# A change to a kernel

A Trainium2 kernel in Tile for eight cores. Each change is traced through the code before it is run; then its result is given, and at the end why.

## The inputs

From the reference program:

~~~python
D_MODEL = 2048
BATCH = 1
SEQ = 256
DEPTH = 1
CTX_LEN = 256
GRID_W = 64
N_BRANCH = 4
BRANCH_W = D_MODEL // N_BRANCH
GROUP_W = 128
N_GROUPS = BRANCH_W // GROUP_W
N_IN_SLICES = 8
IN_W = N_IN_SLICES * BRANCH_W
POOL_WINDOWS = (2, 4, 8, 16)
CHUNK = 128
CONV_W = 4
LRU_C = 8.0
NA_HEADS = N_GROUPS
NA_HEAD_DIM = GROUP_W
NA_WIN_R = 8
NA_WIN_C = 16
D_FF = -(-(8 * D_MODEL) // (3 * 256)) * 256
EPS = 1e-6
NEG_INF = -1e30
kernel_name = "hybrid_pool_sgu_rglru_natten_gated_merge"
_drawn_inputs = setup_float32
def setup_float32(seed: int = 0) -> dict:
    key = jax.random.key(0)
    ks = jax.random.split(key, 32)
    f32 = jnp.float32
    D = D_MODEL
    def nrm(k, shape, std):
        return jax.random.normal(k, shape, f32) * std
    a_c = jax.random.uniform(ks[21], (DEPTH, 2, BRANCH_W), f32, 0.9, 0.999)
    a_base = a_c ** (1.0 / LRU_C)
    return {
        "x": nrm(ks[0], (BATCH, SEQ, D), 1.0),
        "c": nrm(ks[1], (BATCH, D), 1.0),
        "ctx": nrm(ks[2], (BATCH, CTX_LEN, D), 1.0),
        "c_ctx": nrm(ks[3], (D,), 1.0),
        "w_mod": nrm(ks[4], (DEPTH, D, 6 * D), 0.5 * D ** -0.5),
        "b_mod": nrm(ks[5], (DEPTH, 6 * D), 0.02),
        "g_mix": 1.0 + nrm(ks[6], (DEPTH, D), 0.02),
        "g_ffn": 1.0 + nrm(ks[7], (DEPTH, D), 0.02),
        "g_final": 1.0 + nrm(ks[8], (D,), 0.02),
        "w_in": nrm(ks[9], (DEPTH, D, IN_W), D ** -0.5),
        "w_pool": nrm(ks[10], (DEPTH, N_GROUPS, GROUP_W, GROUP_W), GROUP_W ** -0.5),
        "pool_scale": 1.0 + nrm(ks[11], (DEPTH, BRANCH_W), 0.1),
        "gmlp_ln_g": 1.0 + nrm(ks[12], (DEPTH, BRANCH_W), 0.02),
        "w_sp": nrm(ks[13], (DEPTH, N_GROUPS, CHUNK, CHUNK), CHUNK ** -0.5),
        "b_sp": 1.0 + nrm(ks[14], (DEPTH, N_GROUPS, CHUNK), 0.1),
        "conv_w": nrm(ks[15], (DEPTH, CONV_W, BRANCH_W), CONV_W ** -0.5),
        "conv_b": nrm(ks[16], (DEPTH, BRANCH_W), 0.02),
        "w_rg": nrm(ks[17], (DEPTH, 2, N_GROUPS, GROUP_W, GROUP_W), GROUP_W ** -0.5),
        "b_rg": nrm(ks[18], (DEPTH, 2, BRANCH_W), 0.1),
        "w_ig": nrm(ks[19], (DEPTH, 2, N_GROUPS, GROUP_W, GROUP_W), GROUP_W ** -0.5),
        "b_ig": nrm(ks[20], (DEPTH, 2, BRANCH_W), 0.1),
        "lru_lam": jnp.log(a_base) - jnp.log1p(-a_base),
        "rpb": nrm(ks[22], (DEPTH, NA_HEADS, 2 * NA_WIN_R - 1, 2 * NA_WIN_C - 1), 0.1),
        "w_branch": nrm(ks[23], (DEPTH, N_BRANCH, BRANCH_W, D), BRANCH_W ** -0.5),
        "w_gate": nrm(ks[24], (DEPTH, D, N_BRANCH, D), D ** -0.5),
        "w_out": nrm(ks[25], (DEPTH, D, D), D ** -0.5),
        "w_ffn_gate": nrm(ks[26], (DEPTH, D, D_FF), D ** -0.5),
        "w_ffn_up": nrm(ks[27], (DEPTH, D, D_FF), D ** -0.5),
        "w_ffn_down": nrm(ks[28], (DEPTH, D_FF, D), D_FF ** -0.5),
    }
def setup_float32(seed=0):
    import zlib
    import numpy as np
    out = dict(_drawn_inputs(seed))
    spreads = {}
    factors = {'g_mix': 5.79,
     'g_ffn': 33.597,
     'g_final': 23.021,
     'pool_scale': 14.576,
     'gmlp_ln_g': 67.16,
     'b_sp': 14.015,
     'b_rg': 23.971,
     'b_ig': 20.673,
     'rpb': 200.0,
     'conv_b': 10.387}
    for name, (base, spread) in spreads.items():
        noise = np.random.default_rng([zlib.crc32(name.encode()), seed]).standard_normal(out[name].shape)
        drawn = base * np.exp(spread * noise) if base else spread * noise
        out[name] = __import__('jax').numpy.asarray(drawn.astype(out[name].dtype))
    for name, factor in factors.items():
        out[name] = (out[name] * factor).astype(out[name].dtype)
    return out
def setup_inputs():
    return {k: jnp.asarray(v).astype(jnp.bfloat16) for k, v in setup_float32(0).items()}
~~~

## The kernel

This version passes the check below. Parts that the changes do not touch are left out, as marked.

~~~python
from contextlib import ExitStack
from concourse import mybir
import concourse.bass as bass
AF = mybir.ActivationFunctionType
OP = mybir.AluOpType
BF = mybir.dt.bfloat16
F32 = mybir.dt.float32
ET = mybir.EngineType
AX = ("core_a", "core_b", "hbm")
GX = ("core_a", "core_b")
G8 = [list(range(8))]
EPS = 1e-6
NEG = -1e30
FB = 704
def input_shard_spec():
    return {
        "ctx": (None, AX, None),
        "w_gate": (None, None, None, AX),
        "w_branch": (None, None, None, AX),
        "w_out": (None, None, AX),
        "w_ffn_gate": (None, None, AX),
        "w_ffn_up": (None, None, AX),
# ... lines 23 to 37 left out
def kernel(tc, ins, outs):
    nc = tc.nc
    V, S, PE, PL, SP = nc.vector, nc.scalar, nc.tensor, nc.gpsimd, nc.sync
    es = ExitStack()
    with es:
# ... lines 43 to 46 left out
        def bank(dt=F32):
            return psp.tile([128, 512] if dt == F32 else [128, 1024], dt, name="ps", tag="ps")
        hx = keep.tile([128, 8, 516], BF, name="hx")
        cx = keep.tile([128, 8, 512], BF, name="cx")
        m1g = keep.tile([128, 8, 4, 2], F32, name="m1g")
        m2g = keep.tile([128, 8, 4], F32, name="m2g")
        stg = keep.tile([128, 8, 4], F32, name="stg")
        ag = [keep.tile([128, 8, 6 + h, 128], BF, name=f"ag{h}") for h in range(2)]
# ... lines 55 to 61 left out
        incs = {}
        def send(i, dst, src, a2a=False):
            pat = "R p S f -> S p R f" if a2a else "R p f -> S p R f"
            if len(dst.shape) == 4:
                dst = dst.rearrange("p r a b -> p r (a b)")
            kw = {"rearrange": pat} if a2a else {"repeat": pat}
            incs[i] = (cc.remote_dma_broadcast_einops(dst, src, remote_sem=cc.sems[i], **kw), dst)
        def wait(i):
            inc, dst = incs[i]
            cc.wait_inc(cc.sems[i], inc, acquire=[dst])
# ... lines 72 to 75 left out
        xcn = ring.tile([128, 2, 2048], BF, name="rg", tag="rg")
        xc, xn = xcn[0:64, 0, :], xcn[0:64, 1, :]
        S.dma_start(out=xcn[32:64, 0, :], in_=ins["ctx"][0])
        vr1 = keep.tile([48, 128], BF, name="vr1")
        S.dma_start(out=vr1[0:16, :], in_=rows(ins["c"][0]))
        S.dma_start(out=vr1[16:32, :], in_=rows(ins["c_ctx"][:]))
        S.dma_start(out=vr1[32:48, :], in_=rows(ins["g_mix"][0]))
        ident = keep.tile([128, 128], BF, name="ident")
        PL.memset(ident[:], 0.0)
        PL.affine_select(out=ident[:], in_=ident[:], compare_op=OP.not_equal, fill=1.0, base=0,
                         pattern=[[-1, 128]], channel_multiplier=1)
        epst = keep.tile([128, 1], F32, name="epst")
        V.memset(epst[:], EPS)
        ones = keep.tile([128, 128], BF, name="ones")
        V.memset(ones[:], 1.0)
        tab = keep.tile([128, 3, 8], F32, name="tab")
# ... lines 92 to 96 left out
        cv = keep.tile([128, 3, 1], F32, name="cv")
        V.tensor_copy(cv[:], tab[:, :, bass.ds(pv, 1)])
        hw, hh, fl = cv[:, 0, :], cv[:, 1, :], cv[:, 2, :]
        vr2 = keep.tile([26, 128], BF, name="vr2")
        vr4 = keep.tile([8, 128], BF, name="vr4")
        vr3 = keep.tile([4, 128], BF, name="vr3")
        VC1 = keep.tile([128, 48], F32, name="VC1")
        VC2 = keep.tile([128, 38], F32, name="VC2")
        tiny = keep.tile([128, 2], F32, name="tiny")
        scr = keep.tile([1, 128], BF, name="scr")
        with tc.manual_schedule(engines={ET.PE, ET.SP, ET.Pool, ET.DVE, ET.Activation}):
            nthr = [0]
            def hold(ap):
                i = nthr[0]
                nthr[0] += 1
                SP.dma_start(out=scr[0:1, i * 2:i * 2 + 2], in_=ap[0:1, 0:2])
            hist = []
            def load(out, in_, probe, depth=3):
                if len(hist) >= depth and len(hist) % 2 == 0:
                    hold(hist[-depth])
                SP.dma_start(out=out, in_=in_)
                hist.append(probe)
            wgd = ins["w_gate"][0].rearrange("(k p) n c -> p k n c", p=128)
            gw = [ring.tile([128, 16, 256], BF, name="rg", tag="rg")]
# ... lines 121 to 125 left out
            for i in range(2):
                w = ring.tile([128, 8, 512], BF, name="rg", tag="rg")
# ... lines 128 to 134 left out
            T = st(1) * 1536 + st(2) * 512 + st(4) * 1536 + st(5) * 512 - st(7) * 1024
            offP = nc.s_assert_within(T - st(3) * 1792 - st(6) * 2816 + 1536, 0, 3840, skip_runtime_bounds_check_because=why)
            offQ = nc.s_assert_within(T - st(3) * 2304 - st(6) * 1280 + 768, 0, 3840, skip_runtime_bounds_check_because=why)
            for i, a in ((0, rows(ins["g_ffn"][0])), (16, ins["conv_w"][0]), (20, ins["conv_b"][:, :]),
                         (21, ins["b_rg"][0]), (22, ins["b_ig"][0]), (23, ins["lru_lam"][0]), (24, ins["pool_scale"][:, :]),
                         (25, ins["gmlp_ln_g"][:, :])):
                PL.dma_start(out=vr2[i:i + a.shape[0], :], in_=a)
            S.activation(tiny[:, 0:1], epst[:], AF.Sqrt)
            ss = keep.tile([64, 4], F32, name="ss")
            CUT = 1152
            S.activation(xn[:, 0:CUT], xc[:, 0:CUT], AF.Square, accum_out=ss[:, 0:1])
            V.tensor_tensor_reduce(xn[:, CUT:2048], xc[:, CUT:2048], xc[:, CUT:2048], 1.0, 0.0, OP.mult, OP.add, ss[:, 1:2])
            V.tensor_tensor(ss[:, 2:3], ss[:, 0:1], ss[:, 1:2], op=OP.add)
            S.activation(ss[:, 3:4], ss[:, 2:3], AF.Sqrt, scale=1.0 / 2048, bias=epst[0:64, :])
            V.reciprocal(ss[:, 3:4], ss[:, 3:4])
            for q in range(2):
                V.tensor_scalar(xn[:, q * 1024:q * 1024 + 1024], xc[:, q * 1024:q * 1024 + 1024], ss[:, 3:4], None, op0=OP.mult)
            pst = bank(BF)
            PE.transpose(pst[:, 0:48], vr1[:, :], ident[0:48, 0:48])
            V.tensor_copy(VC1[:], pst[:, 0:48])
            th32 = p1.tile([128, 32], F32, name="th32")
            S.activation(th32[:], VC1[:, 0:32], AF.Tanh, scale=0.5)
            pb = bank(BF)
            for k in range(16):
                PE.transpose(pb[:, k * 64:k * 64 + 64], xn[:, k * 128:k * 128 + 128], ident[0:64, 0:64])
            pbv = pb[:].rearrange("p (k s t) -> p k s t", k=16, s=2)
            xs = p1.tile([128, 16, 32], BF, name="xs", tag="sel")
            cs_ = p1.tile([128, 16, 32], BF, name="cs_", tag="cs")
            V.tensor_copy(xs[:], pbv[:, :, 0, :])
            send(0, hx[:, :, 0:512], xs[:].rearrange("p a b -> p (a b)"))
            sc = keep.tile([128, 2, 16], BF, name="sc")
            V.scalar_tensor_tensor(sc[:].rearrange("p a b -> p (a b)"), th32[:], 1.0, VC1[:, 0:32], op0=OP.add, op1=OP.mult)
            S.activation(tiny[:, 1:2], epst[:], AF.Sqrt)
            hold(xs[0:1, 0, 0:16])
            wf = p1.tile([128, 16, 2, FB], BF, name="wf")
            win_d = ins["w_in"][0].rearrange("(k p) c -> p k c", p=128)
            winw = wf[:].rearrange("p k u c -> p (k u c)")[:, 0:8192].rearrange("p (k c) -> p k c", k=16)
            def load_win(k0, k1):
                for c, off in ((0, offP), (256, offQ)):
                    SP.dma_start(out=winw[:, k0:k1, c:c + 256], in_=win_d[:, k0:k1, bass.ds(off, 256)])
            load_win(0, 4)
            m1 = p1.tile([128, 4, 2], F32, name="m1")
            negI = p1.tile([128, 128], BF, name="negI")
            PL.memset(negI[:], 0.0)
            for b in (-63, -191):
                PL.affine_select(out=negI[:], in_=negI[:], compare_op=OP.not_equal, fill=1.0, base=b,
                                 pattern=[[1, 128]], channel_multiplier=1)
            D = p1.tile([128, 2, 128], F32, name="D", tag="D")
            PL.iota(D[:], pattern=[[128, 2], [-1, 128]], base=0, channel_multiplier=1,
                    allow_small_or_imprecise_dtypes=True)
            tt = p1.tile([128, 128], F32, name="tt", tag="tt")
            PL.iota(tt[:], pattern=[[1, 128]], base=0, channel_multiplier=0, allow_small_or_imprecise_dtypes=True)
            zc = p1.tile([128, 2, 260], BF, name="zc", tag="zc")
            PL.memset(zc[:], 0.0)
            pm = bank()
            pv2 = bank(BF)
# ... lines 191 to 199 left out
            V.scalar_tensor_tensor(m1[:], pm[:, 0:8].rearrange("p (a b) -> p a b", b=2), 0.5,
                                   VC2[:, 34:38].unsqueeze(2).broadcast_to([128, 4, 2]), op0=OP.mult, op1=OP.add)
            send(1, m1g[:].rearrange("p r a b -> p r (a b)"), m1[:].rearrange("p a b -> p (a b)"))
            hold(m1[:].rearrange("p a b -> p (a b)").bitcast(BF))
            load_win(4, 8)
            load_win(8, 12)
            load_win(12, 16)
            xo = p1.tile([128, 2, 256], BF, name="xo", tag="lsum")
            SP.dma_start(out=xo[:], in_=ins["x"][0].rearrange("(t p) d -> p t d", p=128)[:, :, bass.ds(pd * 256, 256)])
            wpool = p1.tile([128, 128], BF, name="wpool")
            wsp = p1.tile([128, 128], BF, name="wsp")
            wrg = p1.tile([128, 128], BF, name="wrg")
            wig = p1.tile([128, 128], BF, name="wig")
            bspb = p1.tile([128, 128], BF, name="bspb")
            biasT = p1.tile([128, 4, 64], BF, name="biasT")
            def load256(view):
                w = ring.tile([128, 16, 256], BF, name="rg", tag="rg")
                for q in range(2):
                    load(w[:, q * 8:q * 8 + 8, :], view[:, q * 8:q * 8 + 8, :], w[0:1, q * 8, 0:16])
                return w
# ... lines 220 to 224 left out
            hT = p1.tile([128, 16, 256], BF, name="hT", tag="hT")
            cT = p1.tile([128, 16, 256], BF, name="cT", tag="cT")
            A1 = p1.tile([128, 2, 16], F32, name="A1")
# ... lines 228 to 230 left out
            def modulate(s, ks):
                src, dst = ((hx, hT), (cx, cT))[s]
                for k in ks:
                    o_ = dst[:, k, :].rearrange("p (r t) -> p r t", r=8)
                    i_ = src[:, :, k * 32:k * 32 + 32]
                    bias = m1g[:, k // 4, k % 4, s:s + 1]
                    if k % 3 == 2 and (s == 0 or k > 8):
                        S.activation(o_, i_, AF.Identity, scale=A1[:, s, k:k + 1], bias=bias)
                    else:
                        V.tensor_scalar(o_, i_, A1[:, s, k:k + 1], bias, op0=OP.mult, op1=OP.add)
            modulate(0, range(16))
            S.copy(cs_[:], pbv[:, :, 1, :])
            send(2, cx[:], cs_[:].rearrange("p a b -> p (a b)"))
            wait(2)
            hold(cs_[0:1, 0, 0:16])
# ... lines 246 to 252 left out
            hoff = p1.tile([128, 3], F32, name="hoff")
# ... lines 254 to 258 left out
            cnt = p1.tile([128, 128], F32, name="cnt", tag="cnt")
            rcn = p1.tile([128, 128], F32, name="rcn", tag="rcn")
            lo = p1.tile([128, 128], F32, name="lo", tag="lo")
# ... lines 262 to 265 left out
            bm = p1.tile([128, 2, 128], F32, name="bm", tag="bm")
            band = p1.tile([128, 2, 128], BF, name="band")
            be = p1.tile([128, 2, 128], F32, name="be", tag="be")
            V.tensor_scalar(bm[:], D[:], hoff[:, 1:2], None, op0=OP.is_ge)
            V.scalar_tensor_tensor(bm[:], D[:], hw, bm[:], op0=OP.is_lt, op1=OP.mult)
            V.scalar_tensor_tensor(be[:], D[:], 0.0, cnt[:].unsqueeze(1).broadcast_to([128, 2, 128]), op0=OP.is_equal, op1=OP.mult)
            V.tensor_tensor(band[:], bm[:], be[:], op=OP.subtract)
            dg = p1.tile([128, 4, 128], BF, name="dg", tag="dg")
            for i in range(4):
                V.tensor_scalar(dg[:, i, :], ident[:], VC2[:, 24 + i:25 + i], None, op0=OP.mult)
            lk = p1.tile([128, 3], F32, name="lk")
            S.activation(lk[:, 0:1], VC2[:, 31:32], AF.Softplus, scale=-1.0)
            V.tensor_scalar(lk[:, 0:1], lk[:, 0:1], -4.0, None, op0=OP.mult)
            V.tensor_scalar(lk[:, 1:3], VC2[:, 29:31], 0.5, None, op0=OP.mult)
# ... lines 280 to 286 left out
            sx = p1.tile([128, 2, 2, 2, 2, 128], BF, name="sx", tag="b4")
# ... lines 288 to 294 left out
            V.tensor_copy(sxv[:, :, 1], sxv[:, :, 0])
            send(3, rx, sx[:].rearrange("p a b h t c -> p (a b h) (t c)"), a2a=True)
            hold(sx[0:1, 1, 1, 1, 1, 0:16])
            gw.append(load256(wgd[:, :, 1, :]))
            gw.append(ring.tile([128, 16, 256], BF, name="rg", tag="rg"))
# ... lines 300 to 306 left out
            st6 = p1.tile([128, 2, 6], F32, name="st6")
            mv = p1.tile([128, 2, 2], F32, name="mv")
# ... lines 309 to 312 left out
            V.reciprocal(mv[:, :, 1], mv[:, :, 1])
            send(15, stg[:], mv[:].rearrange("p a b -> p (a b)"))
            for rr in range(2):
                bt = biasT[rr * 64:rr * 64 + 64]
                PL.affine_select(out=bt[:, :, 0:48], in_=bt[:, :, 0:48], compare_op=OP.is_ge, fill=NEG,
                                 base=-55, pattern=[[0, 4], [1, 48]], channel_multiplier=1)
                PL.affine_select(out=bt[:, :, 16:64], in_=bt[:, :, 16:64], compare_op=OP.is_ge, fill=NEG,
                                 base=54, pattern=[[0, 4], [-1, 48]], channel_multiplier=-1)
            gth = keep.tile([128, 4, 2, 256], BF, name="gth")
            gstate = [0, None]
            def fill(m):
                for _ in range(m):
                    i = gstate[0]
                    if i == 128:
                        return
                    n, cb, k = i // 32, i // 16 % 2, i % 16
                    if k == 0:
                        gstate[1] = bank()
                    PE.matmul(gstate[1][:, 0:256], gw[n][:, k, cb * 128:cb * 128 + 128], hT[:, k, :], start=k == 0, stop=k == 15)
                    if k == 15:
                        S.activation(gth[:, n, cb, :], gstate[1][:, 0:256], AF.Tanh, scale=0.5)
                    gstate[0] += 1
            wait(3)
# ... lines 336 to 343 left out
            sel = p1.tile([128, 3, 2, 128], BF, name="sel", tag="sel")
            hv = p1.tile([128, 3, 128], BF, name="hv")
            uq = p1.tile([128, 256], BF, name="uq", tag="uq")
            cs = p1.tile([128, 3, 2, 128], BF, name="cs", tag="cs")
            stl = p1.tile([128, 2], F32, name="stl")
            sq = p1.tile([128, 2, 2, 2, 2, 128], BF, name="sq", tag="c4")
# ... lines 350 to 352 left out
            V.tensor_copy(sq[:, 1].rearrange("p g h t c -> p (g h t c)"), sq[:, 0].rearrange("p g h t c -> p (g h t c)"))
            send(5, rc, sq[:].rearrange("p x g h t c -> p (x g h) (t c)"), a2a=True)
            V.tensor_copy(sel[:].rearrange("p k t c -> p k (t c)"), rx[:, bass.ds(g3, 3), :])
            wait(5)
# ... lines 357 to 362 left out
            ssw = [ring.tile([128, 8, 512], BF, name="rg", tag="rg") for _ in range(2)]
            def load_ss(k0, k1):
                w = ssw[k0 // 8][:, k0 % 8:k0 % 8 + k1 - k0, :]
                load(w, wmod[:, k0:k1, bass.ds(pd * 512 + 6144, 512)], w[0:1, 0, 0:16])
# ... lines 367 to 374 left out
            kT = p1.tile([128, 512], BF, name="kT", tag="kT")
            qT = p1.tile([128, 128], BF, name="qT")
            zv = p1.tile([128, 512], BF, name="zv", tag="zv")
            wspT = p1.tile([128, 128], BF, name="wspT")
            uT = p1.tile([128, 128], BF, name="uT")
            gl = p1.tile([128, 256], BF, name="gl", tag="gl")
            glh = p1.tile([128, 2, 256], BF, name="glh")
            lg = p1.tile([128, 256], BF, name="lg", tag="lg")
            gq = p1.tile([128, 256], F32, name="gq")
            nmx = p1.tile([128, 3], F32, name="nmx")
            pr = p1.tile([128, 512], BF, name="pr", tag="pr")
            prT = p1.tile([128, 4, 128], BF, name="prT", tag="prT")
            ys = p1.tile([128, 640], BF, name="ys", tag="ys")
            sg = p1.tile([128, 128], F32, name="sg", tag="tt")
            po = p1.tile([128, 128], BF, name="po")
            lrA = p1.tile([128, 4, 512], F32, name="lrA", tag="cT")
            lrB = p1.tile([128, 4, 512], F32, name="lrB", tag="lrB")
            thr, thi, t2, aa = (lrA[:, i, :] for i in range(4))
            av, sqt, hf, hbk = (lrB[:, i, :] for i in range(4))
            X, C = slice(256, 512), slice(0, 256)
            def conv(s, w):
                for i in range(4):
                    PE.matmul(pz[:, w], dg[:, i, :], zc[:, s, i:i + 256], start=i == 0, stop=i == 3)
                S.activation(zv[:, w], pz[:, w], AF.Identity, bias=VC2[:, 28:29])
            def lru_gates(w):
                PE.matmul(pR[:, w], wrg[:], zv[:, w], start=True, stop=True)
                PE.matmul(pI[:, w], wig[:], zv[:, w], start=True, stop=True)
                S.activation(thr[:, w], pR[:, w], AF.Tanh, scale=0.5, bias=lk[:, 1:2])
                S.activation(av[:, w], thr[:, w], AF.Exp, scale=lk[:, 0:1], bias=lk[:, 0:1])
                S.activation(t2[:, w], thr[:, w], AF.Tanh, scale=lk[:, 0:1], bias=lk[:, 0:1])
                S.activation(thi[:, w], pI[:, w], AF.Tanh, scale=0.5, bias=lk[:, 2:3])
            def lru_v(w):
                V.tensor_tensor(aa[:, w], av[:, w], av[:, w], op=OP.mult)
                V.scalar_tensor_tensor(aa[:, w], aa[:, w], 1.0, t2[:, w], op0=OP.add, op1=OP.mult)
# ... lines 409 to 451 left out
            V.scalar_tensor_tensor(thi[:, X], thi[:, X], 1.0, zv[:, X], op0=OP.add, op1=OP.mult)
            V.tensor_reduce(nmx[:, 0:1], pS[:], axis=mybir.AxisListType.X, op=OP.max, negate=True)
            lru_gates(C)
            V.tensor_scalar(gq[:], gq[:], 0.044715, 1.0, op0=OP.mult, op1=OP.add)
            V.tensor_tensor(gq[:], gq[:], lg[:], op=OP.mult)
            lru_v(C)
            S.activation(pr[:], pS[:], AF.Exp, bias=nmx[:, 0:1], accum_out=nmx[:, 1:2])
            S.activation(gq[:], gq[:], AF.Tanh, scale=0.7978845608028654)
            V.scalar_tensor_tensor(thi[:, C], thi[:, C], 1.0, zv[:, C], op0=OP.add, op1=OP.mult)
            for w in (C, X):
                S.activation(sqt[:, w], aa[:, w], AF.Sqrt, scale=-1.0)
            V.reciprocal(nmx[:, 2:3], nmx[:, 1:2])
            V.tensor_scalar(pr[:], pr[:], nmx[:, 2:3], None, op0=OP.mult)
# ... lines 465 to 476 left out
            S.copy(prT[:].rearrange("p a b -> p (a b)"), pP[:, 0:512])
            S.activation(ys[:, 256:384], pY[:, 128:256], AF.Copy, scale=VC2[:, 32:33])
            V.scalar_tensor_tensor(thi[:, C], thi[:, C], 0.5, sqt[:, C], op0=OP.mult, op1=OP.mult)
            V.tensor_tensor_scan(hbk[:, 0:256][:, ::-1], av[:, 0:256][:, ::-1], thi[:, 0:256][:, ::-1], 0.0, op0=OP.mult, op1=OP.add)
            V.scalar_tensor_tensor(thi[:, X], thi[:, X], 0.5, sqt[:, X], op0=OP.mult, op1=OP.mult)
            V.tensor_tensor_scan(hbk[:, 256:512][:, ::-1], av[:, 256:512][:, ::-1], thi[:, 256:512][:, ::-1], hbk[:, 0:1], op0=OP.mult, op1=OP.add)
            PL.tensor_tensor(hbk[:, X], hbk[:, X], glh[:, 1, :], op=OP.mult)
            V.tensor_tensor_scan(hf, av, thi, 0.0, op0=OP.mult, op1=OP.add)
            fill(28)
# ... lines 486 to 490 left out
            V.tensor_tensor(ys[:, 384:640], hf[:, X], hbk[:, X], op=OP.add)
            send(4, yg, ys[:])
            fgd = ins["w_ffn_gate"][0].rearrange("(k p) c -> p k c", p=128)
            fud = ins["w_ffn_up"][0].rearrange("(k p) c -> p k c", p=128)
            wfl = [((0, 256), u, k0, k1) for u, k0, k1 in ((0, 0, 4), (0, 4, 8), (1, 0, 8), (0, 8, 16), (1, 8, 16))]
            wfl += [((256, 704), u, q * 8, q * 8 + 8) for q in range(2) for u in range(2)]
            def load_wf(n, free=True):
                for _ in range(n):
                    (c0, c1), u, k0, k1 = wfl.pop(0)
                    o_, i_ = wf[:, k0:k1, u, c0:c1], (fgd, fud)[u][:, k0:k1, c0:c1]
                    if free:
                        SP.dma_start(out=o_, in_=i_)
                    else:
                        load(o_, i_, wf[0:1, k0, u, c0:c0 + 16])
# ... lines 505 to 507 left out
            wo = ring.tile([128, 16, 256], BF, name="rg", tag="rg")
            def load_wo(k0, k1):
                load(wo[:, k0:k1, :], ins["w_out"][0].rearrange("(k p) c -> p k c", p=128)[:, k0:k1, :], wo[0:1, k0, 0:16])
            load_wo(0, 8)
            fill(128)
            xoT = keep.tile([128, 2, 256], BF, name="xoT")
# ... lines 514 to 518 left out
            lsum = p1.tile([128, 4, 256], BF, name="lsum", tag="lsum")
            ygv = yg.rearrange("p (g d) f -> p g d f", d=2)
            gfb = keep.tile([128, 256], BF, name="gfb")
            SP.dma_start(out=gfb[:], in_=ins["g_final"][bass.ds(pd * 256, 256)].partition_broadcast(128))
            def merge(h):
                prod = p1.tile([128, 2, 2, 2, 128], F32, name="prod", tag="b4")
                md = p1.tile([128, 2, 128], BF, name="md", tag=f"md{h}")
# ... lines 526 to 532 left out
                                o_ = n % 2 * 256 + cb * 128
                                PE.matmul(pmm[:, o_:o_ + 128], wb[:, n * 4 + g, cb * 128:cb * 128 + 128], mov,
                                          start=g == 0, stop=g == 3)
                    V.scalar_tensor_tensor(prod[:, i].rearrange("p n c t -> p (n c) t"),
                                           gth[:, 2 * i:2 * i + 2, :, h * 128:h * 128 + 128].rearrange("p n c t -> p (n c) t"), 1.0,
                                           pmm[:].rearrange("p (m t) -> p m t", m=4), op0=OP.add, op1=OP.mult)
                    V.tensor_tensor(prod[:, i, 0], prod[:, i, 0], prod[:, i, 1], op=OP.add)
                V.tensor_tensor(md[:], prod[:, 0, 0], prod[:, 1, 0], op=OP.add)
                send(6 + h, mgg[h], md[:].rearrange("p a b -> p (a b)"))
                hold(md[0:1, 0, 0:16])
                if h == 0:
                    load_wo(8, 16)
                else:
                    load_wf(2)
            pm2 = bank()
            def mod2(ks):
                for k in ks:
                    for j in range(4):
                        PE.matmul(pm2[:, j:j + 1], ssw[k // 8][:, k % 8, j * 128:j * 128 + 128], sc[:, 0, k:k + 1],
                                  start=k == 0 and j == 0, stop=k == 15 and j == 3)
            mod2(range(15))
            pv4 = bank(BF)
            PE.transpose(pv4[:, 0:8], vr4[:, :], ident[0:8, 0:8])
            V.tensor_copy(VC2[:, 16:24], pv4[:, 0:8])
            wait(4)
            V.tensor_tensor(lsum[:], ygv[:, :, 0, 384:640], ygv[:, :, 1, 384:640], op=OP.add)
            merge(0)
            merge(1)
            mod2(range(15, 16))
            m2 = p1.tile([128, 4], F32, name="m2")
            V.scalar_tensor_tensor(m2[:], pm2[:, 0:4], 0.5, VC2[:, 16:20], op0=OP.mult, op1=OP.add)
            send(8, m2g[:], m2[:])
            pm1b = bank()
            for j in range(2):
                for k in range(16):
                    PE.matmul(pm1b[:, j:j + 1], g1w[:, k, j * 128:j * 128 + 128], sc[:, 0, k:k + 1], start=k == 0, stop=k == 15)
            gt1 = p1.tile([128, 2], F32, name="gt1")
            V.scalar_tensor_tensor(gt1[:], pm1b[:, 0:2], 0.5, VC2[:, 20:22], op0=OP.mult, op1=OP.add)
            V.tensor_scalar(gt1[:], gt1[:], 0.5, None, op0=OP.mult)
            wm = bank()
            for _ in range(8):
                PE.matmul(wm[:], ident[:], wb[:, 0:2, :].rearrange("p a b -> p (a b)"), start=True, stop=True)
            xm = [p1.tile([128, 2, 128], BF, name=f"xm{h}") for h in range(2)]
            def outproj(h):
                pq = bank()
                for q in range(2):
                    for cb in range(2):
                        for kb in range(q * 8, q * 8 + 8):
                            PE.matmul(pq[:, cb * 128:cb * 128 + 128], wo[:, kb, cb * 128:cb * 128 + 128],
                                      mgg[h][:, kb // 2, kb % 2, :], start=kb == 0 and cb == 0, stop=kb == 15 and cb == 1)
                for cb in range(2):
                    V.scalar_tensor_tensor(xm[h][:, cb, :], pq[:, cb * 128:cb * 128 + 128], gt1[:, cb:cb + 1],
                                           xoT[:, cb, h * 128:h * 128 + 128], op0=OP.mult, op1=OP.add)
                send(9 + h, xg[h], xm[h][:].rearrange("p a b -> p (a b)"))
                hold(xm[h][0:1, 1, 0:16])
                load_wf(1)
            wait(6)
            wait(7)
            outproj(0)
            outproj(1)
            for i in (8, 9, 10):
                wait(i)
            m2f = m2g[:].rearrange("p a b -> p (a b)")
            A2 = p1.tile([128, 16], F32, name="A2")
            V.scalar_tensor_tensor(A2[:], m2f[:, 16:32], 1.0, VC2[:, 0:16], op0=OP.add, op1=OP.mult)
            load_wf(5, False)
            wdt = [ring.tile([128, 16, 256], BF, name="rg", tag="rg") for _ in range(3)]
            g2w = ring.tile([128, 16, 256], BF, name="rg", tag="rg")
            wd5 = p1.tile([128, 4, 256], BF, name="wd5")
            fdd = ins["w_ffn_down"][0].rearrange("(r f) c -> r f c", f=FB)
            def load_g2(q):
                load(g2w[:, q * 8:q * 8 + 8, :], wmod[:, q * 8:q * 8 + 8, bass.ds(pd * 256 + 10240, 256)], g2w[0:1, q * 8, 0:16], 4)
            for r in range(8):
                i, o = divmod(r, 3)
                if r >= 6:
                    load_g2(r - 6)
                load(wdt[i][:, o * 5:o * 5 + 5, :], fdd[r, 0:640, :].rearrange("(j p) c -> p j c", p=128), wdt[i][0:1, o * 5, 0:16], 4)
            for e in range(2):
                SP.dma_start(out=wd5[e * 64:e * 64 + 64], in_=fdd[:, 640:704, :].rearrange("(r e) p c -> p r e c", e=2)[:, :, e, :])
            wft = p1.tile([128, 16, 2, 64], BF, name="wft", tag="hT")
            bgu = p1.tile([128, 12], F32, name="bgu")
            act = [p1.tile([128, 6, 128], BF, name=f"act{h}", tag=("lsum", "ys")[h]) for h in range(2)]
            xA = [p1.tile([128, 16, 130], BF, name=f"xA{h}", tag=t) for h, t in ((0, "lrB"), (1, "cT"))]
            rB = [p1.tile([128, 128], F32, name=f"rB{h}", tag=("tt", "cnt")[h]) for h in range(2)]
            sqr = [None, None]
            def ffn_in(h):
                V.tensor_copy(xA[h][:, :, 128:129], m2f[:, 0:16].unsqueeze(2))
                for k in range(16):
                    V.tensor_scalar(xA[h][:, k, 0:128], xg[h][:, k // 2, k % 2, :], A2[:, k:k + 1], None, op0=OP.mult)
                sqr[h] = p1.tile([128, 8, 256], BF, name="sqr", tag=("c4", "b4")[h])
                S.activation(sqr[h][:], xg[h].rearrange("p r a b -> p r (a b)"), AF.Square)
                PL.tensor_tensor(sqr[h][:, 0:4], sqr[h][:, 0:4], sqr[h][:, 4:8], op=OP.add)
            pjk = {}
            def ffn_pair(j0, h, kh):
                if kh == 0:
                    for j in (j0, j0 + 1):
                        pjk[h, j] = bank()
                for u in range(2):
                    for k in range(kh * 8, kh * 8 + 8):
                        for j in (j0, j0 + 1):
                            PE.matmul(pjk[h, j][:, u * 256:u * 256 + 129], wf[:, k, u, j * 128:j * 128 + 128], xA[h][:, k, 0:129],
                                      start=k == 0 and u == 0, stop=k == 15 and u == 1)
            def ffn_four(h, kh):
                if kh == 0:
                    pjk[h, 4] = bank()
                for u in range(2):
                    for k in range(kh * 8, kh * 8 + 8):
                        PE.matmul(pjk[h, 4][:, u * 256:u * 256 + 129], wf[:, k, u, 512:640], xA[h][:, k, 0:129],
                                  start=k == 0 and u == 0, stop=k == 15 and u == 1)
            def row_scale(g):
                pr2 = bank()
                for k in range(8):
                    PE.matmul(pr2[:, 0:128], ones[:], sqr[g][:, k // 2, k % 2 * 128:k % 2 * 128 + 128], start=k == 0, stop=k == 7)
                S.activation(rB[g][:], pr2[:, 0:128], AF.Sqrt, scale=1.0 / 2048, bias=epst[:])
                V.reciprocal(rB[g][:], rB[g][:])
            def ffn_up(h, js):
                for j in js:
                    pp = pjk[h, j] if j < 5 else bank()
                    if j == 4:
                        ffn_four(h, 1)
                    if j == 5:
                        for k in range(16):
                            PE.matmul(pp[:, 0:129], wft[:, k].rearrange("p u c -> p (u c)"), xA[h][:, k, 0:129],
                                      start=k == 0, stop=k == 15)
                    t1 = p1.tile([128, 2, 128], F32, name="t1", tag=("D", "bm")[j % 2])
                    s1 = p1.tile([128, 128], F32, name="s1", tag=("rcn", "lo")[j % 2])
                    if j < 5:
                        ppv = pp[:].rearrange("p (u t) -> p u t", u=2)
                        if h == 0:
                            V.tensor_copy(bgu[:, 2 * j:2 * j + 2], ppv[:, :, 128])
                        V.tensor_tensor(t1[:], ppv[:, :, 0:128], rB[h][:].unsqueeze(1).broadcast_to([128, 2, 128]), op=OP.mult)
                        S.activation(s1[:], t1[:, 0], AF.Silu, bias=bgu[:, 2 * j:2 * j + 1])
                        V.scalar_tensor_tensor(act[h][:, j, :], t1[:, 1], bgu[:, 2 * j + 1:2 * j + 2], s1[:], op0=OP.add, op1=OP.mult)
                    else:
                        for u in range(2):
                            ps_ = slice(u * 64, u * 64 + 64)
                            if h == 0:
                                V.tensor_copy(bgu[0:64, 10 + u:11 + u], pp[ps_, 128:129])
                            V.tensor_tensor(t1[0:64, u], pp[ps_, 0:128], rB[h][ps_], op=OP.mult)
                        S.activation(s1[0:64], t1[0:64, 0], AF.Silu, bias=bgu[0:64, 10:11])
                        V.scalar_tensor_tensor(s1[0:64], t1[0:64, 1], bgu[0:64, 11:12], s1[0:64], op0=OP.add, op1=OP.mult)
                        V.tensor_scalar(act[h][0:64, 5, :], s1[0:64], hoff[0:64, 2:3], None, op0=OP.mult)
                        V.tensor_scalar(act[h][64:128, 5, :], s1[0:64], hh[0:64], None, op0=OP.mult)
            gate = p1.tile([1, 2, 2], BF, name="gate")
            xmt, gtb = [], p1.tile([128, 256], F32, name="gtb", tag="zc")
            def residual_rows(h):
                pt = bank(BF)
                for cb in range(2):
                    PE.transpose(pt[:, cb * 128:cb * 128 + 128], xm[h][:, cb, :], ident[:])
                t = p1.tile([128, 256], BF, name="xmt", tag=("gl", "lg")[h])
                S.copy(t[:], pt[:, 0:256])
                xmt.append(t)
            ffn_in(0)
            ffn_in(1)
            ffn_pair(0, 0, 0)
            ffn_pair(0, 1, 0)
            row_scale(0)
            def send_act(i, h, q):
                send(i, ag[h][:, :, q * 2:q * 2 + 2, :], act[h][:, q * 2:q * 2 + 2, :].rearrange("p a b -> p (a b)"))
                wait(i)
            def gt2_mm(pm3, ks):
                for k in ks:
                    for j in range(2):
                        PE.matmul(pm3[:, j:j + 1], g2w[:, k, j * 128:j * 128 + 128], sc[:, 0, k:k + 1],
                                  start=k == 0 and j == 0, stop=k == 15 and j == 1)
            def gt2_rows(pm3):
                g2c = p1.tile([128, 2], F32, name="g2c")
                gt2 = p1.tile([128, 2, 128], BF, name="gt2")
                V.scalar_tensor_tensor(g2c[:], pm3[:, 0:2], 0.5, VC2[:, 22:24], op0=OP.mult, op1=OP.add)
                V.tensor_copy(gt2[:], g2c[:].unsqueeze(2).broadcast_to([128, 2, 128]))
                return gt2
            for q in range(3):
                if q == 1:
                    ffn_pair(2, 0, 0)
                    ffn_pair(2, 1, 0)
                    for h in range(2):
                        ffn_four(h, 0)
                for h in range(2):
                    if q < 2:
                        ffn_pair(q * 2, h, 1)
                    if q == 0 and h == 0:
                        row_scale(1)
                    if q == 2 and h == 1:
                        for j in (4, 5):
                            ffn_up(h, (j,))
                            if j == 4:
                                PL.tensor_copy(gate[:], g2w[0:1, 8:16:4, 0:2])
                            send({4: 19, 5: 21}[j], ag[h][:, :, j, :], act[h][:, j, :])
                            wait({4: 19, 5: 21}[j])
                    else:
                        ffn_up(h, range(q * 2, q * 2 + 2))
                        send_act((11, 12, 16, 17, 18)[q * 2 + h], h, q)
                    if q == 0 and h == 1:
                        for u in range(2):
                            PL.tensor_copy(wft[:, :, u, :], wf[:, :, u, 640:704])
            residual_rows(0)
            residual_rows(1)
            S.activation(tiny[:, 0:1], epst[:], AF.Sqrt)
            ob = ring.tile([128, 2, 8, 256], BF, name="rg", tag="rg")
            so = [p1.tile([128, 2, 130], BF, name=f"so{h}") for h in range(2)]
            sm = [p1.tile([128, 4], F32, name=f"sm{h}") for h in range(2)]
            tls = [None, None]
            def down_a(h, cs, o_, rs, jp):
                for r, j in [(r, j) for r in rs for j in (2 * jp, 2 * jp + 1)]:
                    PE.matmul(o_, ag[h][:, r, j, :], wdt[r // 3][:, r % 3 * 5 + j, cs], start=r == 0 and j == 0, stop=False)
            def down_4(h, cs, o_, rs=range(8)):
                for r in rs:
                    PE.matmul(o_, ag[h][:, r, 4, :], wdt[r // 3][:, r % 3 * 5 + 4, cs], start=False, stop=False)
            def down_5(h, cs, o_):
                if h == 0:
                    for r in range(4):
                        PE.matmul(o_, tls[h][:, r, :], wd5[:, r, cs], start=False, stop=r == 3)
                else:
                    for r in range(8):
                        PE.matmul(o_, ag[h][:, r, 5, :], wd5[:, r // 2, cs], start=False, stop=r == 7)
            def tail_sum(h):
                tls[h] = p1.tile([128, 4, 128], BF, name="tl", tag=("pr", "prT")[h])
                agv = ag[h][:, :, 0:6, :].rearrange("p (r e) j t -> p r e j t", e=2)
                V.tensor_tensor(tls[h][:], agv[:, :, 0, 5, :], agv[:, :, 1, 5, :], op=OP.add)
            xn_ = [p1.tile([128, 256], F32, name="xn2", tag=("zv", "kT")[h]) for h in range(2)]
            jk_ = [p1.tile([128, 256], F32, name="jk", tag=("be", "dg")[h]) for h in range(2)]
            fos = [[fo0[:, :, c * 130:c * 130 + 130] for c in range(2)], fo]
            def finish_rows(h, c, po_, i):
                cs = slice(c * 128, c * 128 + 128)
                xn, jk = xn_[h][:, cs], jk_[h][:, cs]
                V.tensor_tensor(xn, po_, gtb[:, cs], op=OP.mult)
                V.tensor_tensor(xn, xn, xmt[h][:, cs], op=OP.add)
                S.activation(jk, xn, AF.Square, accum_out=sm[h][:, 2 + c:3 + c])
                V.tensor_tensor(so[h][:, c, 0:128], xn, gfb[:, cs], op=OP.mult)
                S.activation(so[h][:, c, 128:130], sm[h][:, 2 + c:3 + c].broadcast_to([128, 2]), AF.Copy, scale=0.5)
                send(i, fos[h][c], so[h][:, c, :])
                wait(i)
            def scale(h):
                parts = fos[h]
                for c in range(2):
                    V.tensor_reduce(sm[h][:, c:c + 1], parts[c][:, :, 128:130], axis=mybir.AxisListType.XY, op=OP.add)
                    if c == 0:
                        V.tensor_scalar(sm[h][:, 0:1], sm[h][:, 0:1], 1.0 / 2048, EPS, op0=OP.mult, op1=OP.add)
                S.activation(sm[h][:, 1:2], sm[h][:, 1:2], AF.Sqrt, scale=1.0 / 2048, bias=sm[h][:, 0:1])
                V.reciprocal(sm[h][:, 1:2], sm[h][:, 1:2])
                obv = ob[:, h].rearrange("p r (c f) -> p r c f", c=2)
                for q in range(2):
                    rs_ = slice(q * 4, q * 4 + 4)
                    V.tensor_scalar(obv[:, rs_, 0, :], parts[0][:, rs_, 0:128], sm[h][:, 1:2], None, op0=OP.mult)
                    if q == 0:
                        V.tensor_scalar(obv[:, rs_, 1, :], parts[1][:, rs_, 0:128], sm[h][:, 1:2], None, op0=OP.mult)
                    else:
                        S.activation(obv[:, rs_, 1, :], parts[1][:, rs_, 0:128], AF.Copy, scale=sm[h][:, 1:2])
                    SP.dma_start(out=outs[0][0, h * 128:h * 128 + 128, q * 1024:q * 1024 + 1024], in_=ob[:, h, rs_, :].rearrange("p a b -> p (a b)"))
            C0, C1 = slice(0, 128), slice(128, 256)
            pds = [[bank()[:, 0:128] for _ in range(2)] for _ in range(2)]
            def down_all(rs):
                for jp in range(2):
                    for h in range(2):
                        for c, w in enumerate((C0, C1)):
                            down_a(h, w, pds[h][c], rs, jp)
            down_all(range(5))
            down_all(range(5, 6))
            pm3 = bank()
            gt2_mm(pm3, range(8))
            down_all(range(6, 7))
            gt2_mm(pm3, range(8, 16))
            gt2 = gt2_rows(pm3)
            tail_sum(0)
            for c, w in enumerate((C0, C1)):
                down_4(0, w, pds[0][c], range(7))
            pgt = bank()
            for cb in range(2):
                PE.matmul(pgt[:, cb * 128:cb * 128 + 128], gt2[:, cb, :], ident[:], start=True, stop=True)
            S.copy(gtb[:], pgt[:, 0:256])
            down_all(range(7, 8))
            for c, w in enumerate((C0, C1)):
                down_4(0, w, pds[0][c], range(7, 8))
            for h in range(2):
                if h == 1:
                    for c, w in enumerate((C0, C1)):
                        down_4(1, w, pds[1][c])
                for c, w in enumerate((C0, C1)):
                    down_5(h, w, pds[h][c])
                    finish_rows(h, c, pds[h][c], ((13, 22), (14, 20))[h][c])
            hold(so[1][0:1, 1, 128:130])
            scale(0)
            scale(1)
~~~

## The check

Each version is built for the chip and then run in the instruction-level simulator with its race detector on. The run must end, and the outputs must be finite and agree with the reference within bounds. A version can fail by a data race, a semaphore race, a deadlock, NaN or inf, wrong values, a read of memory that it has not written, or a refusal by the build. The simulator fills memory that was never written with NaN and refuses most reads of bytes that still belong to an earlier tile. Tile gives a tile its slot at its first write; tiles of one tag take their slots in the order in which the code first writes them, while other ready work may be reordered; a deadlock over slots is found when the kernel is built.

## Change 1, to the kernel above

~~~diff
--- before.py
+++ after.py
@@ -730,6 +730,8 @@
             S.activation(tiny[:, 0:1], epst[:], AF.Sqrt)
             ob = ring.tile([128, 2, 8, 256], BF, name="rg", tag="rg")
             so = [p1.tile([128, 2, 130], BF, name=f"so{h}") for h in range(2)]
+            for h in range(2):
+                PL.memset(so[h][:, :, 129:130], 0.0)
             sm = [p1.tile([128, 4], F32, name=f"sm{h}") for h in range(2)]
             tls = [None, None]
             def down_a(h, cs, o_, rs, jp):
@@ -757,9 +759,8 @@
                 xn, jk = xn_[h][:, cs], jk_[h][:, cs]
                 V.tensor_tensor(xn, po_, gtb[:, cs], op=OP.mult)
                 V.tensor_tensor(xn, xn, xmt[h][:, cs], op=OP.add)
-                S.activation(jk, xn, AF.Square, accum_out=sm[h][:, 2 + c:3 + c])
+                S.activation(jk, xn, AF.Square, accum_out=so[h][:, c, 128:129])
                 V.tensor_tensor(so[h][:, c, 0:128], xn, gfb[:, cs], op=OP.mult)
-                S.activation(so[h][:, c, 128:130], sm[h][:, 2 + c:3 + c].broadcast_to([128, 2]), AF.Copy, scale=0.5)
                 send(i, fos[h][c], so[h][:, c, :])
                 wait(i)
             def scale(h):
~~~

### Trace

1. The diff, hunk by hunk.
 - Hunk 1 adds, after the `so` list, a loop with `PL.memset(so[h][:, :, 129:130], 0.0)` for h = 0, 1. It touches the SBUF tiles so0 and so1 (pool p1, [128, 2, 130] BF), column 129 of both c blocks.
 - Hunk 2 redirects `accum_out` of the Square from `sm[h][:, 2 + c:3 + c]` (F32) to `so[h][:, c, 128:129]` (BF).
 - Hunk 2 also removes the ACT copy that wrote `so[h][:, c, 128:130]` with scale 0.5. Shapes, semaphores and sends keep their form.

2. What did the old pair of columns carry? The sum s of 128 squares went to F32 `sm`, then 0.5·s was rounded to bf16 in columns 128 and 129. The reader, `V.tensor_reduce(sm[h][:, c:c + 1], parts[c][:, :, 128:130], axis=XY, op=OP.add)`, adds 8 ranks × 2 columns: 8 × (0.5s + 0.5s). Now column 128 is bf16(s) and column 129 is 0, so each rank gives s + 0. Halving is exact in binary, so bf16(0.5s)·2 equals bf16(s). The value is the same to the bit, if the accumulator is rounded on output as a copy is. The factor agrees.

3. Is a bf16 accumulator output legal? The ScalarE table page says the accumulator adds fp32 results inside the engine, and that bf16 or fp32 operands and the accumulator output work the same whichever table is read. The internal sum is therefore fp32, with one conversion on writing. Could the builder refuse a bf16 accumulation? The printed kernel has a relevant shape: every `accum_out` printed (`ss[:, 0:1]`, `nmx[:, 1:2]`, the old `sm`) is an F32 tile, so none shows a bf16 one accepted. `V.tensor_reduce` with add writes F32 `sm`; `V.tensor_tensor_reduce` writes F32 `ss`. The printed lines neither show a refusal nor an acceptance; the Trainium skill does not say that an accumulator output must be fp32. The question stays open as a builder check on low-precision accumulation.

4. Address of the new output: so is 2 × 130 elements per partition. Column 128 at c = 0 starts at byte 256, at c = 1 at byte (130 + 128)·2 = 516. Both are multiples of 2, as element alignment for bf16 demands. SBUF, not PSUM, so the 4-byte write rule does not bear. The memset covers bytes 258 and 518, one element in each c, on GpSimd, in SBUF: legal.

5. Who writes all bytes of `so[h][:, c, :]` before `send(i, fos[h][c], so[h][:, c, :])`? Columns 0..127 by `V.tensor_tensor(so[h][:, c, 0:128], ...)`, 128 by ACT's accumulator, 129 by Pool's memset. All 130 are written for (h, c) = (0,0), (0,1), (1,0), (1,1). `hold(so[1][0:1, 1, 128:130])` reads columns 128 (ACT) and 129 (Pool), both written.

6. Are three writers ordered with the send? Tile tracks each access of the tile and emits waits for the tile's readers, the memset included. `manual_schedule` names engine queues in program order; the memset is the first write and stands before all else. Column 129 and column 128 share a 4-byte word, yet bytes are disjoint and both are engine writes. No race follows from these lines.

7. Slot at first write: so0 and so1 use their own default tags with names `so0`, `so1`, first written earlier now. Do they need another tile's release? They have no shared tag, so the earlier write waits for none. Pool's queue at that point: `PL.tensor_copy(gate...)` and the `wft` copies precede; the memset waits for nothing from later. The sends of `so`, placed on Pool (`cc` helper left out), come later in program order. No cycle.

8. Removed `sm[h][:, 2:4]`: any remaining reader? `scale` uses columns 0 and 1, both written there before use. No stale read. `jk` is still written by the Square and unread. The ACT table: Square and Copy; removing a Copy drops nothing needed, Sqrt stays primed by `tiny`.

9. Weighing. Values and coverage agree, ordering follows from tile tracking. The riskiest new access is the bf16 `accum_out` at `so[h][:, c, 128:129]`; the closing statement is that the engine's accumulator works in fp32 and the operand may be bf16 and is aligned at bytes 256 and 516. The remaining doubt is a builder refusal of a low-precision accumulator output, not shown by any line. The forecast is a pass.

Verdict before the run: it passes the check (chance of passing: 73 in 100).

### Result

The version was refused by the build.

~~~text
ValueError: Not accumulating in float32! This might be a precision bug. Fix or silence `with nc.allow_low_precision(reason=...):`
~~~

## Trying a fix

Step 3 left this open: `accum_out=so[h][:, c, 128:129]` names a BF tile, and the build answers "Not accumulating in float32!". The sum can land in F32 `sm` and be rounded afterwards; a one-column VectorE copy keeps the removed ScalarE copy out. No other printed `accum_out` is BF.

~~~diff
--- before.py
+++ after.py
@@ -760,6 +760,7 @@
                 V.tensor_tensor(xn, po_, gtb[:, cs], op=OP.mult)
                 V.tensor_tensor(xn, xn, xmt[h][:, cs], op=OP.add)
-                S.activation(jk, xn, AF.Square, accum_out=so[h][:, c, 128:129])
+                S.activation(jk, xn, AF.Square, accum_out=sm[h][:, 2 + c:3 + c])
                 V.tensor_tensor(so[h][:, c, 0:128], xn, gfb[:, cs], op=OP.mult)
+                V.tensor_copy(so[h][:, c, 128:129], sm[h][:, 2 + c:3 + c])
                 send(i, fos[h][c], so[h][:, c, :])
                 wait(i)
~~~

The accumulator output is F32 again, as it was in the passing kernel. Column 128 gets the rounded sum and column 129 the memset's zero, so the reader's total over 8 ranks is unchanged and all 130 columns are written before the send. The new copy follows the Square through `sm`, which Tile orders, and adds no tile or semaphore. The remaining risk is the early Pool memset, which the refusal kept from being run. Chance of passing: 93 in 100.

The patched version passed the check.

The run confirms that with the F32 sum and a separate rounding copy the build accepts the version, and that memset and copy together give right values without a reported race; neither was tested alone, and the patched version was not run on a chip. The patch cures the fault. The message also offers `nc.allow_low_precision`, so landing the sum in F32 `sm` was one way to satisfy the build and not the only one; the other was not tried. The patch gives up writing the sum straight into the sent tile: a VectorE copy replaces the removed ScalarE one. No other printed place needs mending.

## Why change 1 failed

The rule comes from the message: the build wants this activation's `accum_out` written in float32, whatever the engine can convert, unless low precision is expressly allowed. Before the change the sum went to F32 `sm`, and a separate copy, not an accumulation, did the rounding to bf16; that protected these lines.

On a chip. The build refuses this version, so no program exists and nothing reaches a chip.

The trace in hindsight. Step 9 went wrong in its forecast, on a question that step 3 had left open. Step 3 asked the right question, "Could the builder refuse a bf16 accumulation?", and noted correctly that every printed `accum_out` before the change is F32. Step 9 then set against it the statement that the operand may be bf16. That statement concerns what the engine does and says nothing of a builder check. No printed line shows the build accepting a bf16 `accum_out`, so the open question should have weighed more heavily against a pass.

Step 3 also listed `V.tensor_reduce` into `sm` and `V.tensor_tensor_reduce` into `ss` as F32 outputs, which pointed the same way. The factor in step 2 and the byte offsets in step 4 hold. The patched version keeps the memset and the two-column layout, and its pass agrees with them. Step 7's reasoning on Pool's queue plays no part in the refusal.

To carry over. When a change moves an activation's `accum_out` to another tile, check the dtype of the operand passed: this builder refuses such an `accum_out` not written in float32 unless `nc.allow_low_precision` covers it, whatever the engine itself can do.
